# A change to a kernel

A Trainium2 kernel in raw Bass. Each change is traced through the code before it is run; then its result is given, and at the end why.

## The inputs

From the reference program:

~~~python
D_MODEL = 1024
BATCH = 1
SEQ = 256
DEPTH = 1
ATTN_HEADS = 8
HEAD_DIM = 64
ATTN_WIDTH = ATTN_HEADS * HEAD_DIM
Q_BLOCK = 128
POOL_WINDOWS = (2, 4, 8, 16)
POOL_GROUPS = len(POOL_WINDOWS)
POOL_WIDTH = D_MODEL - ATTN_WIDTH
POOL_GROUP_DIM = POOL_WIDTH // POOL_GROUPS
IN_WIDTH = 3 * ATTN_WIDTH + ATTN_HEADS + POOL_WIDTH
N_EXPERT_GROUPS = 4
EXPERTS_PER_GROUP = 8
TOP_K_EXPERT = 2
D_EXPERT = 256
N_MOD = 6
EPS = 1e-6
NEG_INF = -1e30
FGATE_BIAS_INIT = 3.0
CHUNK = 64
SB_HEADS = 8
SB_HEAD_DIM = 64
SB_WIDTH = SB_HEADS * SB_HEAD_DIM
HG_HEADS = 4
HG_HEAD_DIM = 128
HG_WIDTH = HG_HEADS * HG_HEAD_DIM
N_BRANCH = 2
D_FF = 4 * D_MODEL
IN_COLS = 3 * SB_WIDTH + 4 * HG_WIDTH + N_BRANCH * D_MODEL
_drawn_inputs = setup_inputs
def setup_inputs(seed=0):
    out = dict(first_inputs(seed))
    for name, value in second_inputs(seed + 1).items():
        if name != "x":
            out[name + "_2"] = value
    return out
def setup_inputs(seed=0):
    import zlib
    import numpy as np
    out = dict(_drawn_inputs(seed))
    spreads = {}
    factors = {'norm_mix_g': 6.121,
     'norm_ffn_g': 4.22,
     'b_fgate': 47.405,
     'b_router_group': 8.0,
     'b_router_expert': 8.0,
     'b_gate_2': 6.14,
     'lb_logits_2': 3.237,
     'hg_norm_g_2': 3.585}
    for name, (base, spread) in spreads.items():
        noise = np.random.default_rng([zlib.crc32(name.encode()), seed]).standard_normal(out[name].shape)
        drawn = base * np.exp(spread * noise) if base else spread * noise
        out[name] = __import__('jax').numpy.asarray(drawn.astype(out[name].dtype))
    for name, factor in factors.items():
        out[name] = (out[name] * factor).astype(out[name].dtype)
    return out
~~~

## The kernel

This version passes the check below. Parts that the changes do not touch are left out, as marked.

~~~python
import concourse.bass as bass
from concourse import mybir
from contextlib import ExitStack
import numpy as np
D = 1024
NE = 32
CAP = 64
LIM = 64
PASSES = 256 // LIM
NR = 5
NS = 4
CONSTS = [("ident", 128), ("su", 128), ("ui", 128), ("ones", 128), ("neg", 256), ("negst", 128),
          ("iota1", 64), ("desc", 8), ("eid", 32), ("maskA", 8), ("eps", 1), ("hgm", 1024),
          ("reset", 256), ("st01", 128)]
NCONST = sum(n for _, n in CONSTS)
def const_table():
    p = np.arange(128)[:, None]
    f = np.arange(128)[None, :]
    t = {}
    t["ident"] = (p == f)
    t["su"] = (p < f)
    t["ui"] = -1.0 * (p >= f)
# ... lines 23 to 38 left out
def band_table():
    s = np.arange(256)[:, None]
    t = np.arange(256)[None, :]
    out = []
    for w in (2, 4, 8, 16):
        cnt = np.minimum(t + 1, w)
        b = np.where((s <= t) & (s > t - w), 1.0 / cnt, 0.0) - (s == t)
        out.append(b.reshape(2, 128, 256).transpose(1, 0, 2).reshape(128, 512))
    return np.ascontiguousarray(np.concatenate(out, 1).astype(np.float32))
class Line:
    def __init__(self, name, sems):
        self.name, self.sems, self.ops, self.seen = name, sems, [], {}
        self.k, self.n = 0, 0
    def wait(self, *marks):
        for m in marks:
            if m is None:
                continue
            sem, v, key = m
            if self.seen.get(key, 0) < v:
                self.seen[key] = v
                self.ops.append(lambda e, sem=sem, v=v: e.wait_ge(sem, v))
    def run(self, fn, *after):
        self.wait(*after)
        self.ops.append(fn)
    def do(self, fn, *after):
        self.wait(*after)
        if self.n >= 2000:
            self.k, self.n = self.k + 1, 0
        self.n += 1
        sem = self.sems[self.k]
        self.ops.append(lambda e: fn(e).then_inc(sem, 1))
        return (sem, self.n, (self.name, self.k))
    def emit(self, e):
        for op in self.ops:
            op(e)
def build(nc, a, out):
    fp, fr, i32 = mybir.dt.float32, mybir.dt.float32r, mybir.dt.int32
    ACT, ALU, AX = mybir.ActivationFunctionType, mybir.AluOpType, mybir.AxisListType
    root = ExitStack()
    with root:
        def tensors(ctx):
            return lambda name, shape, dt=fp: ctx.enter_context(nc.sbuf_tensor(name, shape, dt))
        def sem(name):
            return root.enter_context(nc.semaphore(name))
        sb = tensors(root)
        PE, A, V, G, S = (Line(n, [sem(f"s_{n}{i}") for i in range(3)]) for n in ("pe", "act", "dve", "pool", "sp"))
        ps = [root.enter_context(nc.psum_tensor(f"ps{i}", [128, 512], fp)) for i in range(8)]
        ydram = nc.dram_tensor("y_scratch", [NE * CAP, D], fp, kind="Internal").ap()
        class Banks:
            def __init__(self, ids, marks=None):
                self.ids, self.k = ids, 0
                self.free = {i: (marks or {}).get(i) for i in ids}
            def take(self):
                i = self.ids[self.k % len(self.ids)]
                self.k += 1
                assert self.free[i] != "held"
                PE.wait(self.free[i])
                self.free[i] = "held"
                return i
# ... lines 98 to 101 left out
        C, at = {}, 0
# ... lines 103 to 105 left out
        X = sb("X", [128, 2, 1024])
        GT = sb("GT", [128, 2048])
        GTM, GTF = GT[:, 0:1024], GT[:, 1024:2048]
        XH = sb("XH", [128, 8, 256], fr)
        XL = sb("XL", [128, 8, 256], fr)
        XT = sb("XT", [128, 8, 256])
# ... lines 112 to 125 left out
        flag = sb("flag", [1, 1], i32)
        idx = sb("idx", [128, 2, 2], i32)
        wgt = sb("wgt", [128, 2, 2])
        n_small = [0]
        def load(dst, src, *after):
            s = sem(f"s_ld{n_small[0]}")
            n_small[0] += 1
            S.run(lambda e: e.dma_start(dst, src).then_inc(s, 16), *after)
            return (s, 16, ("ld", n_small[0]))
        pieces = []
        s_raw = [sem(f"s_raw{i}") for i in range(NR)]
        def half(w, cb, kb):
            return w[:, 4 * kb:4 * kb + 4, 512 * cb:512 * cb + 512]
        w_in, w_out = a["w_in_t"], a["w_out_t"]
        for b in range(4):
            pieces += [("ada", a["w_ada"], b, k) for k in range(2)]
        for b in range(2):
            pieces += [("w", w_in, b, k) for k in range(2)]
        for i in range(4):
            if i < 2:
                pieces += [("w", w_in, 2 + i, k) for k in range(2)]
            else:
                pieces += [("w", w_out, b, 3 - i) for b in range(2)]
            pieces += [("ada", a["w_ada"], 4 + i, k) for k in range(2)]
        for b in range(8, 12):
            pieces += [("ada", a["w_ada"], b, k) for k in range(2)]
        for e in range(NE + 1):
            if e < NE:
                pieces += [("exp", a["w_exp"], e, k) for k in range(2)]
            if e:
                pieces += [("exp", a["w_exp"], e - 1, 2)]
        W2ORDER = [3, 5, 4, 6, 0, 1, 2, 7, 8, 9, 10]
        for b in W2ORDER:
            pieces += [("w", a["w_in_2"], b, k) for k in range(2)]
        for b in range(2):
            pieces += [("w", a["w_o_sb_2"], b, 0), ("w", a["w_o_hg_2"], b, 0)]
        for b in range(2):
            pieces += [("w", a["w_out_2"], b, k) for k in range(2)]
        for j in range(9):
            if j < 8:
                pieces += [("w", a["w_ff1_2"], j, k) for k in range(2)]
            if j:
                pieces += [("w", a["w_ff2_2"], b, j - 1) for b in range(2)]
        landed = {}
        pe_done = {}
# ... lines 171 to 173 left out
        def load_piece(i, after):
            if i >= len(pieces):
                return
            kind, w, b, k = pieces[i]
            if kind == "exp":
                src = w[b, :, 2048 * k:2048 * k + 2048]
                dst = raw[i % NR][:, :]
            else:
                src = half(w, b, k)
                dst = raw[i % NR][:, :].rearrange("p (c n) -> p c n", c=4)
            s = s_raw[i % NR]
            S.run(lambda e: e.dma_start(dst, src).then_inc(s, 16), after)
            landed[i] = (s, 16 * (i // NR + 1), ("raw", i % NR))
        acc_free = [None, None, None]
        acc = []
        ada = {}
        n_first = sum(1 for p in pieces if p[0] == "exp") and [p[0] for p in pieces].index("exp")
        def on_pool(i, j):
            if i < n_first:
                return j < 2
            return pieces[i][3] == 2 if pieces[i][0] == "exp" else j % 3 == 0
        ada_wait = []
        def ada_flush():
            while ada_wait:
                ada_block(ada_wait.pop(0))
        def consume():
            i = st["next"]
            if i >= len(pieces):
                return False
            kind, w, b, k = pieces[i]
            r = raw[i % NR]
            if kind == "ada" and (b >= 4 or b == 1):
                mk = [A.do(lambda e, s_=r[:, 512 * c:512 * c + 512], c_=cact[:, 4 * k + c:4 * k + c + 1]: e.activation(
                    s_, s_, ACT.Copy, scale=c_), landed[i], ada["cact"]) for c in range(4)]
                dst = acc[b % 3]
                if k == 0:
                    m = G.do(lambda e: e.tensor_tensor(dst[:, :], r[:, 0:512], r[:, 512:1024], ALU.add), mk[1], acc_free[b % 3])
                    rest = (2, 3)
                else:
                    m, rest = ada[b], (0, 1, 2, 3)
                for c in rest:
                    m = G.do(lambda e, s_=r[:, 512 * c:512 * c + 512]: e.tensor_tensor(dst[:, :], dst[:, :], s_, ALU.add), mk[c], m)
                ada[b] = m
                st["next"] += 1
                load_piece(i + NR, m)
                ada_flush()
                if k == 1:
                    ada_wait.append(b)
# ... lines 222 to 254 left out
            return True
        def pump(n=1000, kinds=("w", "exp", "ada")):
            while n and st["next"] < len(pieces) and pieces[st["next"]][0] in kinds and consume():
                n -= 1
        def next_w():
            j = st["read"]
            st["read"] += 1
            while j not in split_mark:
                assert consume(), j
            return j, whi[j % NS], wlo[j % NS], split_mark[j]
        def done(j, mark):
            pe_done[j] = mark
        def mm(o, l, r, start, stop):
            return lambda e: e.matmul(o, l, r, start=start, stop=stop, skip_group_check=True)
        def mm3(o, l, r, start, stop, last=None):
            PE.run(mm(o, l[0], r[0], start, False))
            PE.run(mm(o, l[0], r[1], False, False))
            if last:
                return PE.do(mm(o, l[1], r[0], False, stop))
            PE.run(mm(o, l[1], r[0], False, stop))
        def transpose(o, x, p=128):
            return lambda e: e.transpose(o, x, C["ident"][0:p, 0:p])
# ... lines 277 to 296 left out
        def norm_stat(t, after):
            m = A.do(lambda e: e.activation(flat(XT[:, 4 * t:4 * t + 4, :]), X[:, t, :], ACT.Square,
                                            accum_out=ss[:, t:t + 1]), *after)
            m = A.do(lambda e: e.activation(rs[:, t:t + 1], ss[:, t:t + 1], ACT.Ln, bias=C["eps"], scale=1.0 / D), m, ld["cst"])
            return A.do(lambda e: e.activation(rs[:, t:t + 1], rs[:, t:t + 1], ACT.Exp, scale=-0.5), m)
        def flat(x):
            return x.rearrange("p a b -> p (a b)")
        def norm_x(xn, xready, xn_free=(), xt_free=()):
            mx = []
            for t in range(2):
                m = norm_stat(t, (xready[t], *xt_free))
                mx.append(V.do(lambda e, t=t: e.tensor_scalar(xn[:, t, :], X[:, t, :], rs[:, t:t + 1], None, ALU.mult),
                               m, xready[t], *xn_free))
            return mx
        def norm_turn(xn, mx, q):
            k = banks.take()
            for c in (2 * q, 2 * q + 1):
                for t in range(2):
                    o = ps[k][:, 256 * (c % 2) + 128 * t:256 * (c % 2) + 128 * t + 128]
                    f = transpose(o, xn[:, t, 128 * c:128 * c + 128])
                    mp = PE.do(f, mx[t], ld["cst"])
            return k, mp
        def norm(xn, acols, bcols, xready, colready, xn_free=(), hl_free=(), hi_low=True, xt_free=(), mx=None, turned_=None):
            if mx is None:
                mx = norm_x(xn, xready, xn_free, xt_free)
            marks, highs = [], []
            def low(sl, mh):
                return V.do(lambda e: e.tensor_tensor(XL[:, sl, :], XT[:, sl, :], XH[:, sl, :], ALU.subtract), mh, *hl_free)
            for q in range(4):
                k, mp = turned_[q] if turned_ else norm_turn(xn, mx, q)
                for c in (2 * q, 2 * q + 1):
                    src = ps[k][:, 256 * (c % 2):256 * (c % 2) + 256]
                    if bcols is None:
                        f = lambda e, c=c, src=src: e.tensor_scalar(XT[:, c, :], src, acols[:, c:c + 1], None, ALU.mult)
                    else:
                        f = lambda e, c=c, src=src: e.tensor_scalar(XT[:, c, :], src, acols[:, c:c + 1],
                                                                    bcols[:, c:c + 1], ALU.mult, ALU.add)
                    mt = V.do(f, mp, *mx, *colready)
                banks.free[k] = mt
                if hi_low:
                    sl = slice(2 * q, 2 * q + 2)
                    highs.append((sl, A.do(lambda e, sl=sl: e.activation(XH[:, sl, :], XT[:, sl, :], ACT.Copy), mt, *hl_free)))
                    if q:
                        marks.append(low(*highs[q - 1]))
                else:
                    marks.append(mt)
            if hi_low:
                marks.append(low(*highs[3]))
            return marks, mx
        def feature_major(xh, xl, xready, evac):
# ... lines 347 to 349 left out
            for q in range(2):
                k = banks.take()
                for n in (2 * q, 2 * q + 1):
                    o = ps[k][:, 256 * (n % 2):256 * (n % 2) + 256]
                    for c in range(8):
                        h, l = (h0, l0) if c < 4 else (h1, l1)
                        w = slice(512 * (c % 4) + 128 * n, 512 * (c % 4) + 128 * n + 128)
                        last = mm3(o, (h[:, w], l[:, w]), (xh[:, c, :], xl[:, c, :]), c == 0, c == 7,
# ... lines 358 to 360 left out
            done(j1, last)
        def token_major(xh, xl, xready, evac, between=None):
            j0, h0, l0, m0 = next_w()
            j1, h1, l1, m1 = next_w()
            PE.wait(m0, m1, *xready)
            for t in range(2):
                k = banks.take()
                for c in range(8):
                    h, l = (h0, l0) if c < 4 else (h1, l1)
                    w = slice(512 * (c % 4), 512 * (c % 4) + 512)
                    x = slice(128 * t, 128 * t + 128)
                    last = mm3(ps[k][:, :], (xh[:, c, x], xl[:, c, x]), (h[:, w], l[:, w]), c == 0, c == 7, last=(c == 7))
                banks.free[k] = evac(t, ps[k], last)
                if t == 0 and between:
                    between()
            done(j0, last)
            done(j1, last)
        p1 = ExitStack()
        t1 = tensors(p1)
        acc += [t1(f"acc{i}", [128, 512]) for i in range(3)]
        xn = t1("xn", [128, 2, 1024])
        qT = t1("qT", [128, 4, 256])
        kT = t1("kT", [128, 4, 256])
        vt = t1("vt", [128, 2, 512])
        ot = xn[:, 0, :].rearrange("p (a b) -> p a b", a=2)
        ut = xn[:, 1, :].rearrange("p (a b) -> p a b", a=2)
        bands = t1("bands", [128, 4, 2, 256])
        pw = t1("pw", [128, 4, 128])
        dT = t1("dT", [128, 4, 256])
        Sp = [t1(f"Sp{i}", [128, 384]) for i in range(2)]
        pT = [t1(f"pT{i}", [128, 384]) for i in range(2)]
        lf = t1("lf", [128, 2, 8])
        lt = t1("lt", [128, 2, 8])
        lt2 = t1("lt2", [128, 2, 8])
        FF = t1("FF", [128, 2, 32])
        TA = t1("TA", [16, 256])
        TB = t1("TB", [16, 256])
        mxs = t1("mxs", [128, 8, 2])
        sms = t1("sms", [128, 8, 2])
        TM = XT[0:16, :, :]
        ld = {}
        ld["c"] = load(cc[:, :], a["c_t"])
        load_piece(0, None)
        load_piece(1, None)
        ld["cst"] = load(cst[:, :], a["consts"])
        ld["badc"] = load(badc[:, :], a["b_ada_cols"])
        ld["g"] = load(gcol[:, :, :], a["g_cols"])
        for i in range(2, NR):
            load_piece(i, None)
# ... lines 410 to 412 left out
        A.run(lambda e: e.preload_act_table_set("natural_log_exp_and_others"))
        m = A.do(lambda e: e.activation(ce[:, :], cc[:, :], ACT.Exp, scale=-1.0), ld["c"])
        m = V.do(lambda e: e.tensor_scalar(ce[:, :], ce[:, :], 1.0, None, ALU.add), m)
        m = V.do(lambda e: e.reciprocal(ce[:, :], ce[:, :]), m)
        ada["cact"] = V.do(lambda e: e.tensor_tensor(cact[:, :], cc[:, :], ce[:, :], ALU.mult), m, ld["c"])
        pump(4)
        xmx = norm_x(xn, (ld["x"], ld["x"]))
        pump(2)
        xturned = [norm_turn(xn, xmx, q) for q in range(4)]
        pump(2)
        ada_flush()
        ld["bands"] = load(bands[:, :, :, :].rearrange("p a b c -> p (a b c)"), a["bands"])
        ld["pw"] = load(pw[:, :, :], a["w_pool_t"])
# ... lines 426 to 429 left out
        ma = V.do(lambda e: e.tensor_tensor(acol[:, 0, :], acol[:, 0, :], gcol[:, 0, :], ALU.mult), m, ld["g"])
        pump(2)
        xt, mx = norm(xn, acol[:, 0, :], mcol[:, 0, :], None, (ma, ada[("out", 0)], ada[("out", 1)]), mx=xmx, turned_=xturned)
        pump(2)
        def ev_q(dst, scale):
            def ev(q, p, m):
                d = dst[:, 2 * q:2 * q + 2, :].rearrange("p a b -> p (a b)")
                ev.m = A.do(lambda e: e.activation(d, p[:, :], ACT.Copy, scale=scale), m)
                return ev.m
            return ev
        def ev_v(dst, free=()):
            def ev(t, p, m):
                ev.m = A.do(lambda e: e.activation(dst[:, t, :], p[:, :], ACT.Copy), m, *free)
                return ev.m
            return ev
        evs = [ev_q(qT, 0.125), ev_q(kT, 1.0), ev_v(vt), ev_v(ut)]
# ... lines 446 to 490 left out
        sc, tp = {}, {}
        def scores(h):
            r = slice(64 * (h % 2), 64 * (h % 2) + 64)
            k = banks.take()
            for t, n, o0 in ((0, 128, 0), (1, 256, 128)):
                o = ps[k][:, o0:o0 + n]
                PE.run(mm(o, qT[r, h // 2, 128 * t:128 * t + 128], kT[r, h // 2, 0:n], True, False), evs[1].m)
                m = PE.do(mm(o, TM[:, h, 128 * t:128 * t + 128], TB[:, 0:n], False, True), mtm)
            b = h % 2
            for t, n, o0 in ((0, 128, 0), (1, 256, 128)):
                m1 = V.do(lambda e, t=t, n=n, o0=o0: e.tensor_tensor(
                    Sp[b][:, o0:o0 + n], ps[k][:, o0:o0 + n], C["neg"][:, 256 - n:256], ALU.add),
                    m, tp.get(h - 2), ld["cst"])
                m1 = V.do(lambda e, t=t, n=n, o0=o0: e.tensor_reduce(
                    mxs[:, h, t:t + 1], Sp[b][:, o0:o0 + n], AX.X, ALU.max), m1)
            banks.free[k] = m1
            m1 = V.do(lambda e: e.tensor_scalar(mxs[:, h, :], mxs[:, h, :], -1.0, None, ALU.mult), m1)
            for t, n, o0 in ((0, 128, 0), (1, 256, 128)):
                m2 = A.do(lambda e, t=t, n=n, o0=o0: e.activation(
                    Sp[b][:, o0:o0 + n], Sp[b][:, o0:o0 + n], ACT.Exp, bias=mxs[:, h, t:t + 1],
                    accum_out=sms[:, h, t:t + 1]), m1)
            sc[h] = m2
        def turned(h):
            b = h % 2
            k = banks.take()
            for i in range(3):
                m = PE.do(transpose(ps[k][:, 128 * i:128 * i + 128], Sp[b][:, 128 * i:128 * i + 128]), sc[h])
            tp[h] = m
            mv = V.do(lambda e: e.reciprocal(sms[:, h, :], sms[:, h, :]), sc[h])
            mt = V.do(lambda e: e.tensor_copy(pT[b][:, :], ps[k][:, 0:384]), m, tp.get(("pv", h - 2)))
            banks.free[k] = mt
            tp[("t", h)] = mt
        def values(h):
            b = h % 2
            k = banks.take()
            vs = slice(64 * h, 64 * h + 64)
            PE.wait(tp[("t", h)], evs[2].m)
            PE.run(mm(ps[k][:, 0:64], pT[b][:, 0:128], vt[:, 0, vs], True, True))
            PE.run(mm(ps[k][:, 64:128], pT[b][:, 128:256], vt[:, 0, vs], True, False))
# ... lines 530 to 534 left out
            banks.free[k] = m1
            tp[("o", h)] = m1
        cat = {}
        def pool_window(g):
# ... lines 539 to 548 left out
            banks.free[k2] = m
            mh = A.do(lambda e: e.activation(XH[:, 4 + g, :], dT[:, g, :], ACT.Copy), m, hl_free1)
            cat[4 + g] = V.do(lambda e: e.tensor_tensor(XL[:, 4 + g, :], dT[:, g, :], XH[:, 4 + g, :], ALU.subtract), mh)
        def pair_out(pair):
            k = banks.take()
            for t in range(2):
                m = PE.do(transpose(ps[k][:, 128 * t:128 * t + 128], ot[:, t, 128 * pair:128 * pair + 128]),
                          tp[("o", 2 * pair + 1)])
            mh = A.do(lambda e: e.activation(XH[:, pair, :], ps[k][:, 0:256], ACT.Copy), m, hl_free1)
            ml = V.do(lambda e: e.tensor_tensor(XL[:, pair, :], ps[k][:, 0:256], XH[:, pair, :], ALU.subtract), mh)
            banks.free[k] = ml
            cat[pair] = ml
        scores(0)
        scores(1)
        token_major(XH, XL, xt, evs[3], lambda: (turned(0), scores(2)))
        mproj = evs[3].m
        hl_free1 = pe_done[st["read"] - 1]
        mix = [4, 5, 6, 7]
        PE.wait(*[banks.free[i] for i in mix])
        banks = Banks([0, 1, 2, 3], banks.free)
        mixp = {}
        def mix_part(b, t, kb, first):
            if (b, kb) not in mixp:
                mixp[(b, kb)] = next_w()
            j, h, l, mw = mixp[(b, kb)]
            PE.wait(mw, *[cat[4 * kb + c] for c in range(4)])
            for c in range(4):
                w = slice(512 * c, 512 * c + 512)
                x = slice(128 * t, 128 * t + 128)
                last = mm3(ps[mix[2 * b + t]][:, :], (XH[:, 4 * kb + c, x], XL[:, 4 * kb + c, x]), (h[:, w], l[:, w]),
                           first and c == 0, not first and c == 3, last=(c == 3))
            return j, last
# ... lines 581 to 585 left out
        for i in range(2, 11):
            if 2 < i < 8:
                scores(i)
            if i - 1 < 8:
                turned(i - 1)
            if i - 2 < 8:
                values(i - 2)
            for f in fill.get(i - 2, []):
                f()
            if i >= 4 and i % 2 == 0:
                pair_out((i - 4) // 2)
            pump(1 + i % 2, ("ada", "w"))
        for j, last in parts:
            done(j, last)
        pump(100, ("ada",))
        ada_flush()
        xm = {}
        for t in range(2):
            for b in range(2):
                cs = slice(512 * b, 512 * b + 512)
                j, last = mix_part(b, t, 0, False)
                d, p = xn[:, t, cs], ps[mix[2 * b + t]]
                m1 = V.do(lambda e, d=d, p=p, cs=cs: e.tensor_tensor(d, p[:, :], GTM[:, cs], ALU.mult), last, ada[("out", 4)], ada[("out", 5)])
                xm[t] = V.do(lambda e, d=d, t=t, cs=cs: e.tensor_tensor(X[:, t, cs], X[:, t, cs], d, ALU.add), m1)
                banks.free[mix[2 * b + t]] = m1
                if t == 1:
                    done(j, last)
        banks = Banks(list(range(8)), banks.free)
        p1.close()
        p2 = ExitStack()
        t2 = tensors(p2)
        ym = t2("ym", [128, 2, 1024])
        XNH = t2("XNH", [128, 2, 1024], fr)
        XNL = t2("XNL", [128, 2, 1024], fr)
        RL = t2("RL", [128, 2, 36])
        r4 = [t2(f"r4{i}", [128, 2, 4]) for i in range(2)]
        r8 = [t2(f"r8{i}", [128, 2, 8]) for i in range(4)]
        r2 = [t2(f"r2{i}", [128, 2]) for i in range(6)]
        big = t2("big", [128, 2, 32])
        OH = [t2(f"OH{i}", [128, 2, 32]) for i in range(2)]
        MK = t2("MK", [128, 2, 32])
        RK = t2("RK", [128, 2, 32])
        CN = t2("CN", [128, 32])
        flagf = t2("flagf", [128, 1])
        p2a = ExitStack()
        t2 = tensors(p2a)
        GH = [XH, t2("GH", [128, 8, 256], fr)]
        GL = [XL, t2("GL", [128, 8, 256], fr)]
        SS = [t2(f"SS{i}", [128, 2, 256], fr) for i in range(2)]
        aH = [t2(f"aH{i}", [128, 128], fr) for i in range(2)]
        aL = [t2(f"aL{i}", [128, 128], fr) for i in range(2)]
        hf = [XT[:, 2 * i:2 * i + 2, :].rearrange("p a b -> p (a b)") for i in range(2)]
        sa = [XT[0:64, 4 + i, :] for i in range(2)]
        ac = [XT[0:64, 6 + i, :] for i in range(2)]
        WR = t2("WR", [128, 8, 36])
        RB = t2("RB", [128, 36])
        after1 = (xm[0], xm[1], pe_done[st["read"] - 1])
        S.wait(*after1)
        G.wait(*after1)
        A.wait(*after1)
        ld["wr"] = load(WR[:, :, :], a["w_router"])
        ld["rb"] = load(RB[:, :], a["b_router"][0:1, :].broadcast_to([128, 36]))
        m = V.do(lambda e: e.tensor_scalar(acol[:, 1, :], mcol[:, 3, :], 1.0, None, ALU.add), ada[("out", 8)], ada[("out", 9)])
        ma = V.do(lambda e: e.tensor_tensor(acol[:, 1, :], acol[:, 1, :], gcol[:, 1, :], ALU.mult), m)
        AF, BF = acol[:, 1, :], mcol[:, 2, :]
        xt, mx = norm(ym, AF, BF, (xm[0], xm[1]), (ma, ada[("out", 6)], ada[("out", 7)]), hi_low=False,
                      xn_free=after1)
        mnh = A.do(lambda e: e.activation(XNH[:, :, :], ym[:, :, :], ACT.Copy), *mx)
        mnl = V.do(lambda e: e.tensor_tensor(XNL[:, :, :], ym[:, :, :], XNH[:, :, :], ALU.subtract), mnh)
        k = banks.take()
        for t in range(2):
            for c in range(8):
                f = mm(ps[k][:, 36 * t:36 * t + 36], XT[:, c, 128 * t:128 * t + 128], WR[:, c, :], c == 0, c == 7)
                m = PE.do(f, *xt, ld["wr"])
        def b3(x, n):
            return x.rearrange("p (a b) -> p a b", b=1).broadcast_to([128, x.shape[1], n])
        def row2(x):
            return x.rearrange("p (a b) -> p a b", a=1).broadcast_to([128, 2, x.shape[1]])
        class Chain:
            def __init__(self, m):
                self.m = m
            def __call__(self, fn, *after):
                self.m = V.do(fn, self.m, *after)
                return self.m
        v = Chain(m)
        v(lambda e, k=k: e.tensor_tensor(RL[:, :, :], ps[k][:, 0:72].rearrange("p (a b) -> p a b", a=2), row2(RB[:, :]), ALU.add), ld["rb"])
        banks.free[k] = v.m
        lg, le = RL[:, :, 0:4], RL[:, :, 4:36]
        def first_max(src, n, mx_, hot):
            v(lambda e: e.tensor_reduce(mx_[:, :], src, AX.X, ALU.max))
            v(lambda e: e.tensor_tensor(hot[:, :, :], src, b3(mx_[:, :], n), ALU.is_equal))
            v(lambda e: e.tensor_tensor(hot[:, :, :], hot[:, :, :], row2(C["desc"][:, 8 - n:8]), ALU.mult))
            v(lambda e: e.tensor_reduce(r2[5][:, :], hot[:, :, :], AX.X, ALU.max))
            v(lambda e: e.tensor_tensor(hot[:, :, :], hot[:, :, :], b3(r2[5][:, :], n), ALU.is_equal))
        first_max(lg, 4, r2[0], r4[0])
        md = v(lambda e: e.tensor_tensor(r4[1][:, :, :], lg, b3(r2[0][:, :], 4), ALU.subtract))
        me = A.do(lambda e: e.activation(r4[1][:, :, :], r4[1][:, :, :], ACT.Exp), md)
        b4 = big[:, :, :].rearrange("p t (g e) -> p (t g) e", g=4)
        oh8 = r4[0][:, :, :].rearrange("p t g -> p (t g)").rearrange("p (a b) -> p a b", b=1).broadcast_to([128, 8, 8])
        v(lambda e: e.tensor_copy(big[:, :, :], le))
        v(lambda e: e.tensor_tensor(b4, b4, oh8, ALU.mult))
        for t in range(2):
# ... lines 688 to 714 left out
        def pick(g):
            for t in range(2):
                m = V.do(lambda e, t=t: e.tensor_tensor(
                    SS[g % 2][:, t, :].rearrange("p (a b) -> p a b", a=4),
                    C["iota1"].rearrange("p (a b) -> p a b", a=1).broadcast_to([128, 4, 64]),
                    b3(MK[:, t, 4 * g:4 * g + 4], 64), ALU.is_equal), mrk, ss_free[g % 2])
            return m
# ... lines 722 to 730 left out
        def gather_part(g, q, ms):
            k = gb.take()
            for c in (2 * q, 2 * q + 1):
                o = ps[k][:, 256 * (c % 2):256 * (c % 2) + 256]
                cs = slice(128 * c, 128 * c + 128)
                PE.wait(ms, mnh, mnl)
                PE.run(mm(o, XNH[:, 0, cs], SS[g % 2][:, 0, :], True, False))
                PE.run(mm(o, XNH[:, 1, cs], SS[g % 2][:, 1, :], False, False))
                PE.run(mm(o, XNL[:, 0, cs], SS[g % 2][:, 0, :], False, False))
                m = PE.do(mm(o, XNL[:, 1, cs], SS[g % 2][:, 1, :], False, True))
            if q == 3:
                ss_free[g % 2] = m
            h = hf[q % 2]
            for c in (2 * q, 2 * q + 1):
                mt = A.do(lambda e, c=c: e.activation(h[:, 256 * (c % 2):256 * (c % 2) + 256],
                                                      ps[k][:, 256 * (c % 2):256 * (c % 2) + 256], ACT.Identity,
                                                      bias=BF[:, c:c + 1], scale=AF[:, c:c + 1]), m, hf_free[q % 2])
            gb.free[k] = mt
            sl = slice(2 * q, 2 * q + 2)
            free = gu_done.get(4 * (g - 2) + 3)
            dh = GH[g % 2][:, sl, :].rearrange("p a b -> p (a b)")
            dl = GL[g % 2][:, sl, :].rearrange("p a b -> p (a b)")
            mh = A.do(lambda e: e.activation(dh, h[:, :], ACT.Copy), mt, free)
            ml = V.do(lambda e: e.tensor_tensor(dl, h[:, :], dh, ALU.subtract), mh, free)
            hf_free[q % 2] = ml
            got[(g, q)] = ml
# ... lines 757 to 763 left out
        def gate_up(e, half_):
            g, x = e // 4, e % 4
            if half_ == 0:
                gk[e] = ub.take()
            k = gk[e]
            xs = slice(64 * x, 64 * x + 64)
            j, h, l, mw = next_w()
            PE.wait(mw)
            for c in range(4 * half_, 4 * half_ + 4):
                PE.wait(got[(g, c // 2)])
                w = slice(512 * (c % 4), 512 * (c % 4) + 512)
                last = mm3(ps[k][0:64, :], (GH[g % 2][:, c, xs], GL[g % 2][:, c, xs]), (h[:, w], l[:, w]),
                           c == 0, c == 7, last=(c % 4 == 3))
            done(j, last)
            if half_ == 0:
                return
            gu_done[e] = last
            b = e % 2
            m = A.do(lambda e_: e_.activation(sa[b], ps[k][0:64, 0:256], ACT.Silu), last, sa_free[b])
            mv = V.do(lambda e_: e_.tensor_tensor(ac[b], sa[b], ps[k][0:64, 256:512], ALU.mult), m, ac_free[b])
            sa_free[b] = mv
            ub.free[k] = mv
            gu[e] = mv
        def turn(e):
            b = e % 2
            k = tb.take()
            for i in range(2):
                m = PE.do(transpose(ps[k][:, 64 * i:64 * i + 64], ac[b][:, 128 * i:128 * i + 128], 64), gu[e])
            ac_free[b] = m
            mh = V.do(lambda e_: e_.tensor_copy(aH[b][:, :], ps[k][:, 0:128]), m, at_free[b])
            ml = V.do(lambda e_: e_.tensor_tensor(aL[b][:, :], ps[k][:, 0:128], aH[b][:, :], ALU.subtract), mh)
            tb.free[k] = ml
            return ml
        def down(e, ml):
# ... lines 798 to 800 left out
            for n in range(2):
                k = db.take()
                for f in range(2):
                    w = slice(1024 * f + 512 * n, 1024 * f + 512 * n + 512)
                    fs = slice(64 * f, 64 * f + 64)
                    last = mm3(ps[k][0:64, :], (aH[b][:, fs], aL[b][:, fs]), (h[:, w], l[:, w]), f == 0, f == 1, last=(f == 1))
                dst = ym[0:64, b, 512 * n:512 * n + 512]
                before = y_out.get((e - 2, 1))
                m = A.do(lambda e_, dst=dst, k=k: e_.activation(dst, ps[k][0:64, :], ACT.Copy), last, before, mnl)
                db.free[k] = m
            s = s_y[b]
            S.run(lambda e_: e_.dma_start(ydram[CAP * e:CAP * e + 64, :], ym[0:64, b, :]).then_inc(s, 16), m)
            y_out[(e, 1)] = (s, 16 * (e // 2 + 1), ("y", b))
            done(j, last)
            at_free[b] = last
        ms = pick(0)
        for q in range(4):
            gather_part(0, q, ms)
        inside = [r8[0][:, :, 0], r8[0][:, :, 1]]
        for i in range(2):
            v(lambda e, i=i: e.tensor_tensor(big[:, :, :], RK[:, :, :], OH[i][:, :, :], ALU.mult))
            v(lambda e: e.tensor_reduce(r2[3][:, :], big[:, :, :], AX.X, ALU.add))
            v(lambda e, i=i: e.tensor_scalar(inside[i], r2[3][:, :], float(LIM), None, ALU.is_lt))
            v(lambda e: e.tensor_scalar(r2[3][:, :], r2[3][:, :], LIM - 1.0, None, ALU.min))
            v(lambda e, i=i: e.tensor_tensor(big[:, :, :], OH[i][:, :, :], row2(C["eid"]), ALU.mult))
            v(lambda e: e.tensor_reduce(r2[5][:, :], big[:, :, :], AX.X, ALU.add))
            midx = v(lambda e, i=i: e.tensor_tensor(idx[:, i, :], r2[3][:, :], r2[5][:, :], ALU.add))
        v(lambda e: e.tensor_reduce(r2[3][:, :], r4[1][:, :, :], AX.X, ALU.add), me)
        v(lambda e: e.reciprocal(r2[3][:, :], r2[3][:, :]))
        md = v(lambda e: e.tensor_tensor(r2[4][:, :], r2[2][:, :], r2[1][:, :], ALU.subtract))
        me = A.do(lambda e: e.activation(r2[4][:, :], r2[4][:, :], ACT.Exp), md)
        v(lambda e: e.tensor_scalar(r2[0][:, :], r2[4][:, :], 1.0, None, ALU.add), me)
        v(lambda e: e.reciprocal(r2[0][:, :], r2[0][:, :]))
        v(lambda e: e.tensor_tensor(wgt[:, 0, :], r2[0][:, :], r2[3][:, :], ALU.mult))
        v(lambda e: e.tensor_tensor(wgt[:, 1, :], wgt[:, 0, :], r2[4][:, :], ALU.mult))
        for i in range(2):
            v(lambda e, i=i: e.tensor_tensor(OH[i][:, :, :], OH[i][:, :, :], b3(wgt[:, i, :], 32), ALU.mult))
        v(lambda e: e.tensor_tensor(OH[0][:, :, :], OH[0][:, :, :], OH[1][:, :, :], ALU.add))
        for i in range(2):
            mwgt = v(lambda e, i=i: e.tensor_tensor(wgt[:, i, :], wgt[:, i, :], inside[i], ALU.mult))
        pump()
        ml = None
        for e in range(NE + 1):
            if e < NE:
                gate_up(e, 0)
            if e:
                ml = turn(e - 1)
            pump()
            if e < NE:
                gate_up(e, 1)
                pump()
                g = e // 4 + 1
                if g < NE // 4:
# ... lines 854 to 856 left out
            if e:
                down(e - 1, ml)
                pump()
        moe_end = (pe_done[st["read"] - 1], ub.free[2], ub.free[3], tb.free[4], gb.free[0], gb.free[1],
                   db.free[5], db.free[6], db.free[7], mwgt, *[y_out[(e, 1)] for e in (NE - 2, NE - 1)])
        p2a.close()
        t2 = tensors(p2)
        XW = t2("XW", [128, 6144])
        XS = t2("XS", [128, 2, 64], fr)
        W1 = ym[:, 1, 0:128].rearrange("p (a b) -> p a b", a=2)
        M1 = ym[:, 1, 128:192].rearrange("p (a b) -> p a b", a=2)
        T1 = ym[:, 1, 512:1024]
        Y1 = ym[0:64, 0, :]
        S1 = XT[0:64, 0:4, 64:128]
        A1 = XT[0:64, 4:8, 64:128]
        AT1 = XT[:, 0:2, 128:192]
        WT1 = ym[0:64, 1, 256:512]
# ... lines 874 to 876 left out
        XO = {}
        class Part:
            def __init__(self, name):
                self.name, self.ops, self.n = name, [], 0
            def wait(self, *marks):
                for m in marks:
                    self.ops.append(lambda e, m=m: e.wait_ge(m[0], m[1]))
            def do(self, fn, *after):
                self.wait(*after)
                self.n += 1
                s = lines[self.name]
                self.ops.append(lambda e: fn(e).then_inc(s, 1))
                return (s, self.n)
# ... lines 890 to 937 left out
        def meet(e, name):
            e.sem_inc(s_arr, 1)
            e.wait_ge(go[name], 1)
            e.sem_clear(go[name])
# ... lines 942 to 984 left out
        Y = gates[:, :, :].rearrange("p a b -> p (a b)").rearrange("p (k t d) -> p k t d", k=2, t=2)
        xn2 = ta("xn2", [128, 2, 1024])
        GF = ta("hgk", [128, 4, 256])
        S.wait(*moe_end)
        ld["fin"] = load(GF[:, :, :].rearrange("p a b -> p (a b)"),
                         a["norm_final_g"].rearrange("(a n) -> a n", a=1).broadcast_to([128, 1024]))
        G.wait(*moe_end, midx)
        V.wait(*moe_end)
        A.wait(*moe_end)
        s_g = [sem(f"s_g{i}") for i in range(4)]
        got_y = {}
        for t in range(2):
            for i in range(2):
                s = s_g[2 * t + i]
                G.run(lambda e, t=t, i=i, s=s: e.indirect_dma_start(
                    Y[:, i, t, :], None, ydram[:, :], bass.IndirectOffsetOnAxis(idx[:, i, t:t + 1], 0)).then_inc(s, 16))
                got_y[(t, i)] = (s, 16, ("g", 2 * t + i))
        A.run(lambda e: e.preload_act_table_set("natural_log_exp_and_others"))
        GFB = flat(GF[:, :, :])
        mx, xr = [], []
# ... lines 1005 to 1024 left out
        xt, mx = norm(xn2, gcol[:, 2, :], None, None, (ld["g"],), hl_free=(gu_done[NE - 1],), mx=mx)
# ... lines 1026 to 1045 left out
        E = XT
# ... lines 1047 to 1077 left out
        def ev_silu(dst):
            def ev(q, p, m):
                d = flat(dst[:, 2 * q:2 * q + 2, :])
                m = A.do(lambda e: e.activation(d, p[:, :], ACT.Exp, scale=-1.0), m)
                m = V.do(lambda e: e.tensor_scalar(d, d, 1.0, None, ALU.add), m)
                m = V.do(lambda e: e.reciprocal(d, d), m)
                ev.m = V.do(lambda e: e.tensor_tensor(d, d, p[:, :], ALU.mult), m)
                return ev.m
            return ev
        def gate_ev(base):
            def ev(q, p, m):
                for n in (2 * q, 2 * q + 1):
                    o = 256 * (n % 2)
                    m1 = A.do(lambda e, n=n, o=o: e.activation(gates[:, base + n, :], p[:, o:o + 256], ACT.Exp,
                                                               bias=nbg[:, base + n:base + n + 1], scale=-1.0), m, mnb, mx2)
                d = flat(gates[:, base + 2 * q:base + 2 * q + 2, :])
                m2 = V.do(lambda e: e.tensor_scalar(d, d, 1.0, None, ALU.add), m1)
                gates_m[0] = V.do(lambda e: e.reciprocal(d, d), m2)
                return m1
            return ev
        gates_m = [None]
        auto = [True]
        def fm(ev):
            feature_major(XH, XL, xt, ev)
            pump()
        def tm(ev):
            token_major(XH, XL, xt, ev)
            pump()
# ... lines 1106 to 1120 left out
        def hg_prep(hd):
# ... lines 1122 to 1135 left out
            T = [bc[:, c, 63:64] for c in range(4)]
# ... lines 1137 to 1277 left out
        NON = tmpA[:, 896:1024]
# ... lines 1279 to 1298 left out
        MH = tensors(p3)("MH", [128, 8, 256], fr)
        ML = tensors(p3)("ML", [128, 8, 256], fr)
# ... lines 1301 to 1322 left out
            def ev(t, p, m, b=b):
                cs = slice(512 * b, 512 * b + 512)
                ev.m = V.do(lambda e: e.tensor_tensor(X[:, t, cs], X[:, t, cs], p[:, :], ALU.add), m)
                return ev.m
# ... lines 1327 to 1335 left out
        FH = [t4(f"FH{i}", [128, 4, 256], fr) for i in range(2)]
        FL = [t4(f"FL{i}", [128, 4, 256], fr) for i in range(2)]
        FGB = t4("FGB", [128, 1024])
# ... lines 1339 to 1343 left out
        xt, mx = norm(xn4, gcol[:, 3, :], None, (mx3, mx3), (), hl_free=(hlf,))
# ... lines 1345 to 1353 left out
            def ev(q, p, m):
                sl = slice(2 * q, 2 * q + 2)
                x_ = af[q]
                m = A.do(lambda e: e.activation(x_[:, :], p[:, :], ACT.Relu), m, af_free[q])
                m1 = V.do(lambda e: e.tensor_tensor(x_[:, :], x_[:, :], p[:, :], ALU.mult), m)
                mh = A.do(lambda e: e.activation(flat(FH[j % 2][:, sl, :]), x_[:, :], ACT.Copy), m1, f_free[j % 2])
                ml = V.do(lambda e: e.tensor_tensor(flat(FL[j % 2][:, sl, :]), x_[:, :], flat(FH[j % 2][:, sl, :]), ALU.subtract), mh)
                af_free[q] = ml
                out_m.append(ml)
                return m1
# ... lines 1364 to 1407 left out
def kernel(**inputs):
# ... lines 1409 to 1412 left out
    def chunked(w):
        return w.reshape(w.shape[0] // 128, 128, w.shape[1]).transpose(1, 0, 2)
    def cols(v):
        return v.reshape(-1, 128).T
    x = inputs
    w_in = x["w_in"][0]
# ... lines 1419 to 1456 left out
    for name, v in data.items():
        v = _np.ascontiguousarray(v)
        arrays[f"in_{name}"] = v
        args[name] = nc.dram_tensor(f"in_{name}", v.shape, _mybir.dt.from_np(v.dtype), kind="ExternalInput").ap()
    out = nc.dram_tensor("out_0", (1, 256, 1024), _mybir.dt.float32, kind="ExternalOutput").ap()
# ... lines 1462 to 1465 left out
~~~

## The check

Each version is built for the chip and then run in the instruction-level simulator with its race detector on. The run must end, and the outputs must be finite and agree with the reference within bounds. A version can fail by a data race, a semaphore race, a deadlock, NaN or inf, wrong values, a read of memory that it has not written, or a refusal by the build. The simulator fills memory that was never written with NaN and refuses most reads of bytes that still belong to an earlier tile.

## Change 1, to the kernel above

~~~diff
--- before.py
+++ after.py
@@ -141,14 +141,14 @@
             pieces += [("ada", a["w_ada"], b, k) for k in range(2)]
         for b in range(2):
             pieces += [("w", w_in, b, k) for k in range(2)]
-        for i in range(4):
-            if i < 2:
-                pieces += [("w", w_in, 2 + i, k) for k in range(2)]
-            else:
-                pieces += [("w", w_out, b, 3 - i) for b in range(2)]
-            pieces += [("ada", a["w_ada"], 4 + i, k) for k in range(2)]
-        for b in range(8, 12):
+        for i in range(2, 4):
+            pieces += [("w", w_in, i, k) for k in range(2)]
+            pieces += [("ada", a["w_ada"], 2 + i, k) for k in range(2)]
+        pieces += [("w", w_out, b, 1) for b in range(2)]
+        for b in range(6, 12):
             pieces += [("ada", a["w_ada"], b, k) for k in range(2)]
+            if b == 8:
+                pieces += [("w", w_out, i, 0) for i in range(2)]
         for e in range(NE + 1):
             if e < NE:
                 pieces += [("exp", a["w_exp"], e, k) for k in range(2)]
@@ -191,6 +191,8 @@
         def on_pool(i, j):
             if i < n_first:
                 return j < 2
+            if i < n_first + 3:
+                return True
             return pieces[i][3] == 2 if pieces[i][0] == "exp" else j % 3 == 0
         ada_wait = []
         def ada_flush():
@@ -377,7 +379,6 @@
             done(j1, last)
         p1 = ExitStack()
         t1 = tensors(p1)
-        acc += [t1(f"acc{i}", [128, 512]) for i in range(3)]
         xn = t1("xn", [128, 2, 1024])
         qT = t1("qT", [128, 4, 256])
         kT = t1("kT", [128, 4, 256])
@@ -397,6 +398,7 @@
         TB = t1("TB", [16, 256])
         mxs = t1("mxs", [128, 8, 2])
         sms = t1("sms", [128, 8, 2])
+        acc += [t1(f"acc{i}", [128, 512]) for i in range(3)]
         TM = XT[0:16, :, :]
         ld = {}
         ld["c"] = load(cc[:, :], a["c_t"])
@@ -560,7 +562,7 @@
             cat[pair] = ml
         scores(0)
         scores(1)
-        token_major(XH, XL, xt, evs[3], lambda: (turned(0), scores(2)))
+        token_major(XH, XL, xt, evs[3], lambda: (pump(2), turned(0), scores(2)))
         mproj = evs[3].m
         hl_free1 = pe_done[st["read"] - 1]
         mix = [4, 5, 6, 7]
@@ -598,7 +600,6 @@
         for j, last in parts:
             done(j, last)
         pump(100, ("ada",))
-        ada_flush()
         xm = {}
         for t in range(2):
             for b in range(2):
@@ -614,49 +615,51 @@
         p1.close()
         p2 = ExitStack()
         t2 = tensors(p2)
-        ym = t2("ym", [128, 2, 1024])
-        XNH = t2("XNH", [128, 2, 1024], fr)
-        XNL = t2("XNL", [128, 2, 1024], fr)
-        RL = t2("RL", [128, 2, 36])
-        r4 = [t2(f"r4{i}", [128, 2, 4]) for i in range(2)]
-        r8 = [t2(f"r8{i}", [128, 2, 8]) for i in range(4)]
-        r2 = [t2(f"r2{i}", [128, 2]) for i in range(6)]
         big = t2("big", [128, 2, 32])
         OH = [t2(f"OH{i}", [128, 2, 32]) for i in range(2)]
         MK = t2("MK", [128, 2, 32])
         RK = t2("RK", [128, 2, 32])
         CN = t2("CN", [128, 32])
+        r4 = [t2(f"r4{i}", [128, 2, 4]) for i in range(2)]
+        r8 = [t2(f"r8{i}", [128, 2, 8]) for i in range(4)]
+        r2 = [t2(f"r2{i}", [128, 2]) for i in range(6)]
         flagf = t2("flagf", [128, 1])
+        RL = t2("RL", [128, 2, 36])
+        ym = t2("ym", [128, 2, 1024])
+        XNH = t2("XNH", [128, 2, 1024], fr)
+        XNL = t2("XNL", [128, 2, 1024], fr)
         p2a = ExitStack()
         t2 = tensors(p2a)
+        WR = t2("WR", [128, 8, 36])
+        RB = t2("RB", [128, 36])
         GH = [XH, t2("GH", [128, 8, 256], fr)]
         GL = [XL, t2("GL", [128, 8, 256], fr)]
-        SS = [t2(f"SS{i}", [128, 2, 256], fr) for i in range(2)]
         aH = [t2(f"aH{i}", [128, 128], fr) for i in range(2)]
         aL = [t2(f"aL{i}", [128, 128], fr) for i in range(2)]
         hf = [XT[:, 2 * i:2 * i + 2, :].rearrange("p a b -> p (a b)") for i in range(2)]
         sa = [XT[0:64, 4 + i, :] for i in range(2)]
         ac = [XT[0:64, 6 + i, :] for i in range(2)]
-        WR = t2("WR", [128, 8, 36])
-        RB = t2("RB", [128, 36])
+        SS = [t2(f"SS{i}", [128, 2, 256], fr) for i in range(2)]
         after1 = (xm[0], xm[1], pe_done[st["read"] - 1])
         S.wait(*after1)
         G.wait(*after1)
-        A.wait(*after1)
         ld["wr"] = load(WR[:, :, :], a["w_router"])
         ld["rb"] = load(RB[:, :], a["b_router"][0:1, :].broadcast_to([128, 36]))
         m = V.do(lambda e: e.tensor_scalar(acol[:, 1, :], mcol[:, 3, :], 1.0, None, ALU.add), ada[("out", 8)], ada[("out", 9)])
         ma = V.do(lambda e: e.tensor_tensor(acol[:, 1, :], acol[:, 1, :], gcol[:, 1, :], ALU.mult), m)
         AF, BF = acol[:, 1, :], mcol[:, 2, :]
-        xt, mx = norm(ym, AF, BF, (xm[0], xm[1]), (ma, ada[("out", 6)], ada[("out", 7)]), hi_low=False,
-                      xn_free=after1)
+        mx = norm_x(ym, (xm[0], xm[1]), xt_free=(tp[7],))
+        A.wait(*after1)
+        xt, mx = norm(ym, AF, BF, None, (ma, ada[("out", 6)], ada[("out", 7)]), hi_low=False, mx=mx)
+        pump(2)
+        ada_flush()
         mnh = A.do(lambda e: e.activation(XNH[:, :, :], ym[:, :, :], ACT.Copy), *mx)
         mnl = V.do(lambda e: e.tensor_tensor(XNL[:, :, :], ym[:, :, :], XNH[:, :, :], ALU.subtract), mnh)
         k = banks.take()
-        for t in range(2):
-            for c in range(8):
-                f = mm(ps[k][:, 36 * t:36 * t + 36], XT[:, c, 128 * t:128 * t + 128], WR[:, c, :], c == 0, c == 7)
-                m = PE.do(f, *xt, ld["wr"])
+        for c in range(8):
+            for t in range(2):
+                f = mm(ps[k][:, 36 * t:36 * t + 36], XT[:, c, 128 * t:128 * t + 128], WR[:, c, :], c + t == 0, c == 7)
+                m = PE.do(f, xt[c // 2], ld["wr"])
         def b3(x, n):
             return x.rearrange("p (a b) -> p a b", b=1).broadcast_to([128, x.shape[1], n])
         def row2(x):
@@ -813,34 +816,36 @@
             y_out[(e, 1)] = (s, 16 * (e // 2 + 1), ("y", b))
             done(j, last)
             at_free[b] = last
+        md = v(lambda e: e.tensor_tensor(r2[4][:, :], r2[2][:, :], r2[1][:, :], ALU.subtract))
+        me2 = A.do(lambda e: e.activation(r2[4][:, :], r2[4][:, :], ACT.Exp), md)
+        A.run(lambda e: e.preload_act_table(ACT.Silu))
         ms = pick(0)
         for q in range(4):
             gather_part(0, q, ms)
-        inside = [r8[0][:, :, 0], r8[0][:, :, 1]]
-        for i in range(2):
-            v(lambda e, i=i: e.tensor_tensor(big[:, :, :], RK[:, :, :], OH[i][:, :, :], ALU.mult))
-            v(lambda e: e.tensor_reduce(r2[3][:, :], big[:, :, :], AX.X, ALU.add))
-            v(lambda e, i=i: e.tensor_scalar(inside[i], r2[3][:, :], float(LIM), None, ALU.is_lt))
-            v(lambda e: e.tensor_scalar(r2[3][:, :], r2[3][:, :], LIM - 1.0, None, ALU.min))
-            v(lambda e, i=i: e.tensor_tensor(big[:, :, :], OH[i][:, :, :], row2(C["eid"]), ALU.mult))
-            v(lambda e: e.tensor_reduce(r2[5][:, :], big[:, :, :], AX.X, ALU.add))
-            midx = v(lambda e, i=i: e.tensor_tensor(idx[:, i, :], r2[3][:, :], r2[5][:, :], ALU.add))
-        v(lambda e: e.tensor_reduce(r2[3][:, :], r4[1][:, :, :], AX.X, ALU.add), me)
-        v(lambda e: e.reciprocal(r2[3][:, :], r2[3][:, :]))
-        md = v(lambda e: e.tensor_tensor(r2[4][:, :], r2[2][:, :], r2[1][:, :], ALU.subtract))
-        me = A.do(lambda e: e.activation(r2[4][:, :], r2[4][:, :], ACT.Exp), md)
-        v(lambda e: e.tensor_scalar(r2[0][:, :], r2[4][:, :], 1.0, None, ALU.add), me)
-        v(lambda e: e.reciprocal(r2[0][:, :], r2[0][:, :]))
-        v(lambda e: e.tensor_tensor(wgt[:, 0, :], r2[0][:, :], r2[3][:, :], ALU.mult))
-        v(lambda e: e.tensor_tensor(wgt[:, 1, :], wgt[:, 0, :], r2[4][:, :], ALU.mult))
-        for i in range(2):
-            v(lambda e, i=i: e.tensor_tensor(OH[i][:, :, :], OH[i][:, :, :], b3(wgt[:, i, :], 32), ALU.mult))
-        v(lambda e: e.tensor_tensor(OH[0][:, :, :], OH[0][:, :, :], OH[1][:, :, :], ALU.add))
-        for i in range(2):
-            mwgt = v(lambda e, i=i: e.tensor_tensor(wgt[:, i, :], wgt[:, i, :], inside[i], ALU.mult))
         pump()
         ml = None
         for e in range(NE + 1):
+            if e == 1:
+                inside = [r8[0][:, :, 0], r8[0][:, :, 1]]
+                for i in range(2):
+                    v(lambda e, i=i: e.tensor_tensor(big[:, :, :], RK[:, :, :], OH[i][:, :, :], ALU.mult))
+                    v(lambda e: e.tensor_reduce(r2[3][:, :], big[:, :, :], AX.X, ALU.add))
+                    v(lambda e, i=i: e.tensor_scalar(inside[i], r2[3][:, :], float(LIM), None, ALU.is_lt))
+                    v(lambda e: e.tensor_scalar(r2[3][:, :], r2[3][:, :], LIM - 1.0, None, ALU.min))
+                    v(lambda e, i=i: e.tensor_tensor(big[:, :, :], OH[i][:, :, :], row2(C["eid"]), ALU.mult))
+                    v(lambda e: e.tensor_reduce(r2[5][:, :], big[:, :, :], AX.X, ALU.add))
+                    midx = v(lambda e, i=i: e.tensor_tensor(idx[:, i, :], r2[3][:, :], r2[5][:, :], ALU.add))
+                v(lambda e: e.tensor_reduce(r2[3][:, :], r4[1][:, :, :], AX.X, ALU.add), me)
+                v(lambda e: e.reciprocal(r2[3][:, :], r2[3][:, :]))
+                v(lambda e: e.tensor_scalar(r2[0][:, :], r2[4][:, :], 1.0, None, ALU.add), me2)
+                v(lambda e: e.reciprocal(r2[0][:, :], r2[0][:, :]))
+                v(lambda e: e.tensor_tensor(wgt[:, 0, :], r2[0][:, :], r2[3][:, :], ALU.mult))
+                v(lambda e: e.tensor_tensor(wgt[:, 1, :], wgt[:, 0, :], r2[4][:, :], ALU.mult))
+                for i in range(2):
+                    v(lambda e, i=i: e.tensor_tensor(OH[i][:, :, :], OH[i][:, :, :], b3(wgt[:, i, :], 32), ALU.mult))
+                v(lambda e: e.tensor_tensor(OH[0][:, :, :], OH[0][:, :, :], OH[1][:, :, :], ALU.add))
+                for i in range(2):
+                    mwgt = v(lambda e, i=i: e.tensor_tensor(wgt[:, i, :], wgt[:, i, :], inside[i], ALU.mult))
             if e < NE:
                 gate_up(e, 0)
             if e:
~~~

### Trace

1. Hunks in order.
   - `pieces`: w_in blocks 2 and 3 alternate with ada 4 and 5. Then come w_out kb=1, ada 6 to 8, w_out kb=0 and ada 9 to 11.
   - `on_pool`: it returns True for the first three expert pieces.
   - `acc`: moves from first to last in p1.
   - `token_major(... evs[3] ...)`: gains `pump(2)` in `between`.
   - `ada_flush()` after `pump(100, ("ada",))`: removed.
   - p2 and p2a: the same tensors in another order.
   - Second norm: `norm_x` is hoisted above `A.wait(*after1)` with `xt_free=(tp[7],)`, and `xn_free` is dropped. `pump(2)` and `ada_flush()` follow the norm.
   - Router: c outer, t inner, start on `c + t == 0`, wait on `xt[c // 2]`.
   - Routing weights: md and me2 go before `pick(0)`, a Silu preload is added, and the rest moves to `e == 1`.

2. Piece numbers. ada 0–3 are 0..7, w_in 0 and 1 are 8..11, w_in 2 is 12,13, ada 4 is 14,15, w_in 3 is 16,17, ada 5 is 18,19. w_out kb=1 is 20,21, ada 6–8 are 22..27, w_out kb=0 is 28,29, ada 9–11 are 30..35, and exp starts at 36. Does the order among w pieces still match the `next_w` reads? w_out kb=1 is still w indices 8,9 and kb=0 is 10,11, as before.

3. Could `pump(100, ("ada",))` stop early at a w piece? The last projection's `next_w` forces `next` to at least 18, and `pump(2)` makes it at least 20. The loop i=2..10 pumps 1,2,1,2,1,2,1,2,1 = 13 pieces of kinds ada and w, giving at least 33. That is past 29, and the ada pump then reaches 36. `consume` flushes before it appends b, so block 10 is flushed at b=11, k=0, and only 11 is pending. Outputs 4 to 9, needed by the gate and the second norm, exist.

4. Slots at `pump(2)` inside `between`. w_in 3 holds w indices 6,7, not yet `done`. A new w piece is index 8 or 9, in the slots of 4 and 5, which the previous `token_major` released. Index 10 would need piece 28, ten past 18. How far the left-out lines 446–490 pump is not visible. The bank of t=0 is given back by `banks.free[k] = evac(...)` before `between()`, so an `ada_block` there meets no held bank from this function. All marks waited on come from operations issued earlier, so no cycle arises.

5. `on_pool` returning True for all j: exp pieces with k==2 already took that path for every j. The pieces are SBUF buffers, legal for GpSimd. `pump(2)` after the norm consumes w-like indices 12,13, which reuse the slots of 8,9. Those were marked by `for j, last in parts: done(j, last)`.

6. Addresses inside p1 (bytes per partition from its start): xn 0–8192, qT to 12288, kT to 16384, vt to 20480, bands to 28672, pw to 30720, dT to 34816, Sp to 37888, pT to 40960, small ones to 43584, acc0 to 45632, acc1 to 47680, acc2 to 49728. New p2: small tensors to 2068, ym to 10260, XNH to 18452, XNL to 26644. New p2a: WR and RB to 27940, GH to 36132, GL to 44324, aH and aL to 46372, SS to 50468. Totals do not grow.

7. Is acc2 still intact when block 11 is flushed after the norm? Writes before the flush are ym (below 10260) and the WR and RB loads (below 27940). None reaches acc. SS[0] (46372–48420) covers part of acc1 and acc2. `pick(0)` waits for `mrk`, which comes from the V chain started on the router's matmul mark. The router follows `ada_block(11)` in PE order, and the Trainium skill's TensorE page says matmuls complete in program order. That closes it if `ada_block` reads acc on PE; its body is left out.

8. ym[:,0] occupies 2068–6164, over xn[:,0] and part of xn[:,1]. The t=1 gate writes xn[:,1] on V and xm[1] reads it. With `xn_free` gone, does anything order ym[:,0] after xm[1]? The VectorE page warns that its drain does not make a same-engine read-after-write safe. The A mark for t=0 covers only xm[0] and tp[7]. However, `ma = V.do(..., m)` sits between them in V's queue and waits for V's own count at m. That count lies beyond xm[1], so the sum cannot be reached until xm[1] has incremented. The hazard closes on that wait.

9. ym[:,1] reaches 10260, into qT. qT's last reader is `scores(7)` on PE, before the mix matmul whose `last` gates V's update. ot and ut readers precede it on PE likewise.

10. norm_stat writes XT as scratch before `A.wait(*after1)`. TM is XT[0:16], read by PE in `scores`. `tp[7]` is the transpose after `scores(7)`, and xm[0] waits on a later matmul still. XT is free. The A wait is back in place before mnh writes XNH over qT, kT and vt. WR lands on bands after `S.wait(*after1)`.

11. `norm` with `mx` given skips `norm_x`, so `xready=None` is not indexed. With `hi_low=False`, marks has four entries, so `xt[c // 2]` for c=0..7 is legal, and each mark is of the later c of its pair.

12. Router PSUM. Two column ranges, 0–35 and 36–71, are open together in one bank. Would a second start wipe the first? Start is set only for c=0, t=0. It clears the bank's bits, so t=1 at c=0 finds clear bits and overwrites, and later c accumulate. The Trainium skill's PSUM page gives exactly this idiom: start on the first matmul only, disjoint columns.

13. Moved routing arithmetic. r2[1] and r2[2] must be final before `pick(0)`; their writers are in left-out lines ahead, and nothing in the moved block writes them. The first row's `me` keeps the Exp of r4[1], and `me2` gates the reader of r2[4], so the renaming is right. Chain `v` waits on itself at each step. `pick(g)` reads MK, not OH, so multiplying OH at e==1 disturbs no pick. midx and mwgt are produced before moe_end and the gather use them.

14. `preload_act_table(ACT.Silu)` precedes only Identity and Copy activations until Silu. The skill says the cheap functions are in every set. Both exponentials are issued before it. Whether the builder has this call under this name is not shown; its sibling `preload_act_table_set` is used.

15. Weighing: no certain fault was met. The riskiest new access is ym[:,0] over xn[:,1], closed by `ma`'s wait on m. Remaining doubt lies in `ada_block`, lines 446–490 and the preload call. The forecast is a pass.

Verdict before the run: it passes the check (chance of passing: 83 in 100).

### Result

The version passed the check.

## Why change 1 passed

A near version failed with a data race:

~~~text
RaceCondition: Single-core race (core 0)
WRITE(ym) without proper synchronization with prior op WRITE(acc2) which is Pool instruction #70, but this WRITE is only synchronized with Pool instructions through #63.
Prior Instruction I-1102 :  PL TensorTensor wait:S[s_pool0]>=64 out=[dt.float32@acc2_set:[[512, 128], [1, 512]]] in=[dt.float32@acc2_set:[[512, 128], [1, 512]], dt.float32@raw0_set+1536:[[2048, 128], [1, 512]]] op=AluOpType.add  update:S[s_pool0]++1
[cut]
~~~

From that version to this one (the hunks that bear on the fault; 3 others are left out):

~~~diff
--- before.py
+++ after.py
@@ -380,5 +380,4 @@
         p1 = ExitStack()
         t1 = tensors(p1)
-        acc += [t1(f"acc{i}", [128, 512]) for i in range(3)]
         xn = t1("xn", [128, 2, 1024])
         qT = t1("qT", [128, 4, 256])
@@ -400,4 +399,5 @@
         mxs = t1("mxs", [128, 8, 2])
         sms = t1("sms", [128, 8, 2])
+        acc += [t1(f"acc{i}", [128, 512]) for i in range(3)]
         TM = XT[0:16, :, :]
         ld = {}
@@ -616,11 +616,4 @@
         p2 = ExitStack()
         t2 = tensors(p2)
-        ym = t2("ym", [128, 2, 1024])
-        XNH = t2("XNH", [128, 2, 1024], fr)
-        XNL = t2("XNL", [128, 2, 1024], fr)
-        RL = t2("RL", [128, 2, 36])
-        r4 = [t2(f"r4{i}", [128, 2, 4]) for i in range(2)]
-        r8 = [t2(f"r8{i}", [128, 2, 8]) for i in range(4)]
-        r2 = [t2(f"r2{i}", [128, 2]) for i in range(6)]
         big = t2("big", [128, 2, 32])
         OH = [t2(f"OH{i}", [128, 2, 32]) for i in range(2)]
@@ -628,10 +621,18 @@
         RK = t2("RK", [128, 2, 32])
         CN = t2("CN", [128, 32])
+        r4 = [t2(f"r4{i}", [128, 2, 4]) for i in range(2)]
+        r8 = [t2(f"r8{i}", [128, 2, 8]) for i in range(4)]
+        r2 = [t2(f"r2{i}", [128, 2]) for i in range(6)]
         flagf = t2("flagf", [128, 1])
+        RL = t2("RL", [128, 2, 36])
+        ym = t2("ym", [128, 2, 1024])
+        XNH = t2("XNH", [128, 2, 1024], fr)
+        XNL = t2("XNL", [128, 2, 1024], fr)
         p2a = ExitStack()
         t2 = tensors(p2a)
+        WR = t2("WR", [128, 8, 36])
+        RB = t2("RB", [128, 36])
         GH = [XH, t2("GH", [128, 8, 256], fr)]
         GL = [XL, t2("GL", [128, 8, 256], fr)]
-        SS = [t2(f"SS{i}", [128, 2, 256], fr) for i in range(2)]
         aH = [t2(f"aH{i}", [128, 128], fr) for i in range(2)]
         aL = [t2(f"aL{i}", [128, 128], fr) for i in range(2)]
~~~

The risk was that ada block 11 is still pending when the second norm writes its buffer. Change 1 drops the `ada_flush()` after `pump(100, ("ada",))`, so nothing yet makes V wait for GpSimd's last sums in `acc[11 % 3]`, which is acc2.

The near version shows it. There `acc` comes first in p1, so acc2 covers bytes 4096–6144, and `ym` comes first in p2, covering 0–8192. The message names Pool #70, an add into acc2 from `raw0_set+1536`. That is c=3 of a piece in raw slot 0; piece 35, block 11's second half, is in slot 35 mod 5 = 0. The `ym` write is ordered only through #63. Likely it is the t=1 `tensor_scalar` in `norm_x`.

What keeps the passing version right is `acc += [...]` placed after `sms`: acc begins at 43584, and `ym`, placed after `RL`, ends near 10260. Tensors laid over acc (end of GL, aH, aL, SS) are written later. SS waits for `mrk`, and `ada_flush()` now precedes the router.

In the starting kernel the early `ada_flush()` likely gave the order; the body of `ada_block` is not printed. The rule, from code and message: a VectorE, ScalarE or GpSimd write into a buffer reusing bytes needs a wait or an explicit drain covering the earlier tensor's accesses to those bytes.

The trace in hindsight. The forecast was right. Step 7 decided it, on step 6's layout: acc at 43584–49728, `ym` at 2068–10260, WR and RB up to 27940. These recount correctly, barring padding by the allocator. Step 7 mentions only SS[0] over acc1 and acc2; the end of GL and aH also cover acc0, aL covers acc0 and acc1, and SS[1] (48420–50468) covers the rest of acc2. Steps 4, 5, 7 and 13 lean on left-out lines: 446–490, `parts`, `ada_block`, and the writers of `mrk` and r2. Step 14 leaves the builder call `preload_act_table` unproved. The pass settles these doubts for the check: the build takes the call, and neither the slots nor block 11's sums met a race. It settles nothing about the chip.

To carry over. When a flush is moved later past the point where a scope closes and its bytes are reused, lay out both scopes in bytes and check that each early write of the new scope misses the buffers still pending, or is ordered by a wait or an explicit drain after their last writer and reader.
